# A change to a kernel

A Trainium2 kernel in raw Bass. Each change is traced through the code before it is run; then its result is given, and at the end why.

## The inputs

From the reference program:

~~~python
D_MODEL = 1024
BATCH = 1
SEQ = 512
DEPTH = 2
HEAD_DIM = 64
N_HEADS_A = 8
N_HEADS_B = 8
WIDTH_A = N_HEADS_A * HEAD_DIM
WIDTH_B = N_HEADS_B * HEAD_DIM
DILATED_CONFIGS = ((128, 1), (512, 4), (2048, 16))
SEG = 128
Q_BLOCK = 128
RET_HEADS = 4
RET_QK_DIM = D_MODEL // RET_HEADS
RET_V_DIM = 2 * D_MODEL // RET_HEADS
RET_CHUNK = 128
MLP_HIDDEN = 4 * D_MODEL
RMS_EPS = 1e-6
GN_EPS = 1e-6
EVEN_IN = 3 * WIDTH_A + 3 * WIDTH_B + N_HEADS_B
ODD_IN = 6 * D_MODEL
N_EVEN = (DEPTH + 1) // 2
N_ODD = DEPTH // 2
kernel_name = "hybrid_dilated_fox_retention_trunk"
_drawn_inputs = setup_inputs
def setup_inputs(seed: int = 0) -> dict:
    key = jax.random.key(seed)
    ks = jax.random.split(key, 12)
    f32 = jnp.float32
    out_scale = (2.0 * DEPTH) ** -0.5
    def dense(k, shape, fan_in, scale=1.0):
        return jax.random.normal(k, shape, f32) * (scale * fan_in ** -0.5)
    return {
        "x": jax.random.normal(ks[0], (BATCH, SEQ, D_MODEL), f32),
        "norm_mix_g": 1.0 + 0.02 * jax.random.normal(ks[1], (DEPTH, D_MODEL), f32),
        "norm_ffn_g": 1.0 + 0.02 * jax.random.normal(ks[2], (DEPTH, D_MODEL), f32),
        "even_w_in": dense(ks[3], (N_EVEN, D_MODEL, EVEN_IN), D_MODEL),
        "even_b_f": 2.0 + 0.5 * jax.random.normal(ks[4], (N_EVEN, N_HEADS_B), f32),
        "even_w_out": dense(ks[5], (N_EVEN, WIDTH_A + WIDTH_B, D_MODEL), WIDTH_A + WIDTH_B, out_scale),
        "odd_w_in": dense(ks[6], (N_ODD, D_MODEL, ODD_IN), D_MODEL),
        "odd_w_out": dense(ks[7], (N_ODD, 2 * D_MODEL, D_MODEL), 2 * D_MODEL, out_scale),
        "ffn_w_in": dense(ks[8], (DEPTH, D_MODEL, MLP_HIDDEN), D_MODEL),
        "ffn_w_out": dense(ks[9], (DEPTH, MLP_HIDDEN, D_MODEL), MLP_HIDDEN, out_scale),
        "final_g": 1.0 + 0.02 * jax.random.normal(ks[10], (D_MODEL,), f32),
    }
def setup_inputs(seed=0):
    import zlib
    import numpy as np
    out = dict(_drawn_inputs(seed))
    spreads = {}
    factors = {'norm_mix_g': 3.677, 'norm_ffn_g': 3.289, 'final_g': 2.927}
    for name, (base, spread) in spreads.items():
        noise = np.random.default_rng([zlib.crc32(name.encode()), seed]).standard_normal(out[name].shape)
        drawn = base * np.exp(spread * noise) if base else spread * noise
        out[name] = jnp.asarray(drawn.astype(out[name].dtype))
    for name, factor in factors.items():
        out[name] = (out[name] * factor).astype(out[name].dtype)
    return out
~~~

## The kernel

This version passes the check below. Parts that the changes do not touch are left out, as marked.

~~~python
from contextlib import ExitStack
import numpy as np
import concourse.bass as bass
from concourse import mybir
F32 = mybir.dt.float32
F32R = mybir.dt.float32r
BF16 = mybir.dt.bfloat16
ALU = mybir.AluOpType
ACT = mybir.ActivationFunctionType
P = 128
S = 512
D = 1024
TT = S // P
KT = D // P
# ... lines 15 to 20 left out
CHUNKS = HID // D
EPS = 1e-6
PASSES = ((0, 0), (0, 1), (1, 0))
# ... lines 24 to 47 left out
SECTION = {section: n for n, section in enumerate(SECTIONS)}
# ... lines 49 to 55 left out
USE = {key: n for n, key in enumerate(USES)}
PRODUCT_COUNT = {key: n for n, key in enumerate(k for k in USES if k[0] != "qk")}
SUM_COUNT = {section: 16 * n + 16 for n, section in enumerate(x for x in SECTIONS if x[0] != "qk")}
TILES = {}
for _n, _section in enumerate(SECTIONS):
# ... lines 61 to 87 left out
    if norm in (0, 2):
# ... lines 89 to 120 left out
def e_bank(j):
    return j if j < 4 else j % 2
# ... lines 123 to 131 left out
STEPS = {7: [(0, None, None, None)],
         8: [(1, 0, None, None)],
         9: [(2, 1, 0, None)],
         10: [(3, 2, 1, None)],
         11: [(4, 3, 2, 0)],
         12: [(5, 4, 3, None)],
         13: [(6, 5, 4, 1)],
         14: [(7, 6, 5, None)],
         15: [(None, 7, 6, 2)],
         16: [(None, None, 7, None)],
         17: [(None, None, None, 3)],
         18: [(8, None, None, None)],
         19: [(9, 8, None, None)],
         21: [(10, 9, 8, None)],
         22: [(11, 10, 9, None)],
         23: [(12, 11, 10, 4)],
# ... lines 148 to 154 stand in the diff
OFF = {3: 0, 2: 512, 1: 896, 0: 1152}
def pt_count(h, u):
    mine = [v for v in range(3) if PT_BY_SCALAR[v] == PT_BY_SCALAR[u]]
    return PT_BY_SCALAR[u], len(mine) * h + mine.index(u) + 1
def out_bank(j):
    return {27: 2, 28: 3}.get(j, j % 2)
def value_order(h):
    return (3, 2, 1, 0) if h % 2 else (0, 1, 2, 3)
def trunk(nc, x_in, norm_mix_g, norm_ffn_g, even_w_in, even_b_f, even_w_out, odd_w_in, odd_w_out,
          ffn_w_in, ffn_w_out, final_g, c_ident, c_causal, c_delta, c_lncount, c_decay, out, negc_dram):
    gains = [norm_mix_g[0:1, :], norm_ffn_g[0:1, :], norm_mix_g[1:2, :], norm_ffn_g[1:2, :],
             final_g.rearrange("(a d) -> a d", a=1)]
    x_tiles = x_in.rearrange("b (t p) d -> (b t) p d", p=P)
# ... lines 168 to 172 left out
    with ExitStack() as ctx:
        def sb(name, shape, dt=F32):
            return ctx.enter_context(nc.sbuf_tensor(name, shape, dt))
        def sem(name):
            return ctx.enter_context(nc.semaphore(name))
# ... lines 178 to 181 left out
        x = sb("x", [P, TT, D])
        h_at = nc.sbuf_base
        hT = [sb(f"hT_{part}", [P, KT, S], F32R) for part in ("hi", "lo")]
        arena_r_at = nc.sbuf_base
        arena_r = sb("arena_r", [P, 16, S], F32R)
        gain = sb("gain", [P, D])
        arena_at = nc.sbuf_base
        arena = sb("arena", [P, 10752])
        x_q = nc.alloc_sbuf_tensor_at("x_q", [P, TT * D], F32R, offset=x_at)
        arena_q = nc.alloc_sbuf_tensor_at("arena_q", [P, 10752], F32R, offset=arena_at)
        arena_f = nc.alloc_sbuf_tensor_at("arena_f", [P, KT * NFOX], F32, offset=arena_r_at)
# ... lines 193 to 195 left out
        ident = sb("ident", [P, P])
# ... lines 197 to 204 left out
        rstd = sb("rstd", [P, 4])
# ... lines 206 to 210 left out
        wf = arena_f[:, :].rearrange("p (k n) -> p k n", k=KT)
        wf_stack = arena_q[:, 4096 - GATE_COLS * KT:4096].rearrange("p (k n) -> p k n", k=KT)
        v_sb = x[:, 0:2, :].rearrange("p a (b n) -> p (a b) n", b=2)
        q_stack = arena_q[:, 0:2048].rearrange("p (s h n) -> p s h n", s=2, h=2)
        k_stack = arena_q[:, 2048:4096].rearrange("p (s h n) -> p s h n", s=2, h=2)
        k_lo = x_q[:, 2 * D:4 * D].rearrange("p (s h n) -> p s h n", s=2, h=2)
        ROWS = (slice(0, HD), slice(HD, P))
        prob = arena[:, 4096:6656].rearrange("p (s n) -> p s n", s=2)
        probT = arena[:, 6656:7936]
        table = arena[:, 7936:8960].rearrange("p (s n) -> p s n", s=2)
        delta = arena[:, 8960:9472]
        lncount = arena[:, 9472:9984]
        o_sb = arena[:, 9984:10496]
        gate = arena[0:NFOX, 4096:6144].rearrange("p (s n) -> p s n", s=4)
# ... lines 225 to 230 stand in the diff
        junk_start = arena[:, 8192:9216]
        xn_end = h_f[:, 12288:14336].rearrange("p (s n) -> p s n", s=2)
        junk_end = h_f[:, 14336:15360]
        raw = raw_tiles[:, 0:2, :].rearrange("p i (c e n) -> p (i c) e n", c=2, e=2)
        raws = [raw_tiles[:, i, :] for i in range(4)]
        hf = arena[:, 4096:8192].rearrange("p (k n) -> p k n", k=8)
        a_ring = [arena_q[:, o:o + 2048].rearrange("p (a k n) -> p a k n", a=2, k=4) for o in (8192, 0, 2048)]
        s_tmp = gain[:, :].rearrange("p (k n) -> p k n", k=4)
        LOW, HIGH = slice(0, 256), slice(256, 512)
        H_BLOCK = {A11: 0, A12: 1, A22: 3, S1: 4, S4: 5, S2: 6, S3: 7}
        H_BLOCK_A21 = 2
        def a_blocks(stage):
# ... lines 243 to 245 left out
            if stage == "odd":
                return {i: arena[:, o:o + 1024].rearrange("p (k n) -> p k n", k=4)
# ... lines 248 to 251 left out
        def a_source(stage, op):
            blocks = a_blocks(stage)
            return {A11: blocks["11"], A12: blocks["12"], A22: blocks["22"], S1: s_tmp, S2: s_tmp, S4: blocks["12"],
                    S3: blocks["21"]}[op]
        def xn_of(norm):
            return (xn, xn_start, xn_end, xn_end, xn_end)[norm]
        def panel_part(s, a, k):
            return w_slots[PAIRS[s][k // 4]][:, a, k % 4, :]
# ... lines 260 to 285 left out
        att_tmp = arena[:, 0:1024].rearrange("p (s n) -> p s n", s=2)
        y_sb = arena[:, 0:2048].rearrange("p (t n) -> p t n", t=TT)
        decay = (arena[:, 2048:2560], gain[:, 0:512])
        y_even = arena[:, 2048:4096].rearrange("p (k n) -> p k n", k=4)
        y_odd = arena[:, 8192:10240].rearrange("p (k n) -> p k n", k=4)
        third_tmp = arena[:, 1024:2048].rearrange("p (k n) -> p k n", k=4)
# ... lines 292 to 294 left out
        rv_f = arena[:, 6144:8192].rearrange("p (t n) -> p t n", t=TT)
# ... lines 296 to 298 left out
        bank = [ctx.enter_context(nc.psum_tensor(f"bank{i}", [P, 512], F32)) for i in range(8)]
        raw_landed = [sem(f"raw_landed{c}") for c in range(4)]
        hi_split = sem("hi_split")
        lo_split = sem("lo_split")
        job_done = sem("job_done")
        aev = sem("aev")
        lev = sem("lev")
        dev = sem("dev")
        x_landed = [sem(f"x_landed{t}") for t in range(TT)]
        ident_landed = sem("ident_landed")
        const_landed = sem("const_landed")
        wf_landed = sem("wf_landed")
        gain_landed = sem("gain_landed")
        first_gain = sem("first_gain")
        decay_landed = [sem(f"decay_landed{n}") for n in range(2)]
        consts_made = sem("consts_made")
        half_made = sem("half_made")
# ... lines 316 to 321 stand in the diff
        ss_ready = sem("ss_ready")
        var_ready = sem("var_ready")
        rstd_ready = sem("rstd_ready")
        xn_ready = sem("xn_ready")
        xnT_done = sem("xnT_done")
        hT_hi = sem("hT_hi")
        hT_lo = sem("hT_lo")
        gate_low = sem("gate_low")
        gate_abs = sem("gate_abs")
        gate_min = sem("gate_min")
        gate_exp = sem("gate_exp")
        gate_ln = sem("gate_ln")
        negc_ready = sem("negc_ready")
# ... lines 335 to 399 left out
        def _(sp):
            def load_x(t):
                sp.dma_start(x[:, t, :], x_tiles[t]).then_inc(x_landed[t], 16)
            def quarter(n, c, srcs):
                if n == 0:
                    pass
                else:
                    sp.wait_ge(lo_split, 4 * n + c - 3)
                for e, src in enumerate(srcs):
# ... lines 409 to 411 left out
                    sp.dma_start(dst, src).then_inc(raw_landed[c], 16)
            def plain(w, r0, c0):
                return [w[bass.ds(r0 + P * k, P), bass.ds(c0, 512)] for k in range(KT)]
            def query_key(w, c0, width):
                return [w[P * k:P * k + P, bass.ds(c0, 2 * width)].rearrange("p (w n) -> p w n", w=2)[:, :, 0:256]
                        for k in range(KT)]
            def panel(n, srcs):
                for c in range(4):
                    quarter(n, c, srcs[2 * c:2 * c + 2])
            def e_panel(n):
                kind, i = E_PANELS[n]
                if kind == "v":
                    return plain(w_even, 0, 3 * WA * i + 2 * WA)
                if kind == "qk":
# ... lines 426 to 433 stand in the diff
            load_x(1)
            for c in range(2, 4):
                quarter(0, c, first[2 * c:2 * c + 2])
            load_x(2)
            load_x(3)
            with nc.allow_non_contiguous_dma(reason="eight biases, one a partition"):
                for dst, src in ((causal, c_causal), (delta, c_delta), (lncount, c_lncount),
                                 (bias_f[:, :], even_b_f.rearrange("a f -> f a"))):
                    sp.dma_start(dst, src).then_inc(const_landed, 16)
            sp.dma_start(wf[:, :, :], w_even[:, 6 * WA:6 * WA + NFOX].rearrange("(k p) n -> p k n", p=P)
                         ).then_inc(wf_landed, 16)
            for n in range(1, PAN_O):
                panel(n, e_panel(n))
            sp.wait_ge(pv_done, NHEAD)
            for t in range(TT):
                load_x(t)
            def split_done(key, half):
                sp.wait_ge(m_lo, 2 * USE[key] + half + 1)
            def added_by(section, values, half):
                for value in values:
                    sp.wait_ge(t_made[value][half], SUM_COUNT[section])
            def tile_free(key, half):
                kind, n, part = key
                if (kind, n) == ("mlp", 0):
                    tile = load_tile(key)
                    if tile < 2:
                        sp.wait_ge(lo_split, 4 * (PAN_O - 1) + 2 * tile + half + 1)
                    else:
                        sp.wait_ge(job_done, JOB_O - 4)
# ... lines 463 to 475 left out
            def block_in(key):
# ... lines 477 to 479 left out
                for half in range(2):
                    tile_free(key, half)
                    dst = raws[tile][:, 1024 * half:1024 * half + 1024].rearrange("p (k n) -> p k n", k=2)
                    if kind == "qk":
                        r0 = 512 * k + 256 * half
                        for kk in range(2):
                            src = w_odd[r0 + P * kk:r0 + P * kk + P, 0:2 * D].rearrange("p (w n) -> p w n", w=2)
                            sp.dma_start(dst[:, kk].rearrange("p (w n) -> p w n", w=2),
# ... lines 488 to 493 left out
                    elif kind == "vg":
                        w, r0, c0 = w_odd, 512 * k, 2 * D + 2 * D * c + 512 * n
# ... lines 496 to 498 left out
                    sp.dma_start(dst, src).then_inc(m_landed[2 * tile + half], 16)
            for section in SECTIONS:
                for part in loads_of(*section):
                    block_in((*section, part))
            for t in range(TT - 1):
                sp.wait_ge(xn_ready, 16 + t + 1)
                sp.dma_start(out_tiles[token_tile(4, t)], xn_end[:, t % 2, :]).then_inc(out_saved[t % 2], 16)
            for f in range(2):
                half = slice(512 * f, 512 * f + 512)
                sp.wait_ge(xn_ready, 16 + TT + f)
                sp.dma_start(out_tiles[token_tile(4, TT - 1)][:, half], xn_end[:, 1, half]).then_inc(out_saved[1], 16)
            sp.wait_ge(out_saved[0], 16 * 2)
            sp.wait_ge(out_saved[1], 16 * 3)
# ... lines 512 to 519 stand in the diff
                        else:
                            pe.wait_ge(hT_lo, ht_count(norm, t - 2, b))
                    dst = bank[4 + 2 * (t % 2) + b]
                    for k in range(4):
                        mm = pe.transpose(dst[:, P * k:P * k + P],
                                          xn_of(norm)[:, t % 2, P * (4 * b + k):P * (4 * b + k) + P], ident[:, :])
                    mm.then_inc(xnT_done, 1)
            def first_stage(g, i):
                layer, use = g // CHUNKS, first_use(g, i)
                norm = 2 * layer + 1
                op, value = FIRST[i]
                first = (FIRST_X, FIRST_Z, FIRST_Y, FIRST_Y, FIRST_X, FIRST_X, FIRST_X)[i]
                if g % CHUNKS == 0:
                    if op in (S1, S4, S2, S3):
                        pe.wait_ge(hs_lo, 4 * (norm - 1) + (S1, S4, S2, S3).index(op) + 1)
                    else:
                        pe.wait_ge(hT_lo, ht_count(norm, *{A11: (1, 0), A12: (1, 1), A22: (3, 1)}[op]))
                for b in range(2):
# ... lines 538 to 554 left out
                    elif i == 2:
                        if g % CHUNKS:
                            pe.wait_ge(p_added, added(g - 1, 3, b))
                        else:
                            pe.wait_ge(hT_hi, ht_count(norm, 2, 1))
# ... lines 560 to 565 left out
                    for m in range(2):
# ... lines 567 to 570 left out
                        for k in range(4):
                            if b == 0 and m == 0 and k % 2 == 0:
                                pe.wait_ge(m_lo, 2 * use + k // 2 + 1)
                            for n, (p, q) in enumerate(PASSES):
# ... lines 575 to 580 left out
            def second_stage(g, i, t, turned=None):
# ... lines 582 to 589 left out
                else:
                    pe.wait_ge(hT_hi, ht_count(2 * (g // CHUNKS) + 1, 3, 1))
                if t == 0:
                    pe.wait_ge(a_lo, 7 * g + i + 1)
                for k in range(4):
# ... lines 595 to 601 left out
                    for n, (a, b) in enumerate(PASSES):
                        mm = pe.matmul(bank[first + t][:, :], a_ring[a_slot(g, i)][:, a, k, P * t:P * t + P],
                                       w_slots[use_slot(use)][:, b, k, :],
                                       start=(starts and k == 0 and n == 0), stop=(k == 3 and n == 2), skip_group_check=True)
                mm.then_inc(p_done, 1)
            def mlp(g):
                for i in range(7):
                    first_stage(g, i)
                for i in range(7):
                    for t in range(2):
                        if g == CHUNKS - 1 and i == 6:
                            second_stage(g, i, t, t)
                        else:
                            second_stage(g, i, t)
            def keep_busy(count):
                for _ in range(count):
                    pe.matmul(bank[3][:, :], zeros[:, 0:P], zeros, start=True, stop=True)
# ... lines 619 to 624 stand in the diff
                if ready > 0:
                    pe.wait_ge(logit_ready, ready)
                if u == 0:
                    pe.wait_ge(lev, e_lev(e_job_of(h // 2, 1)))
                dst = bank[2 + q % 2]
                col = 0
                head, st = h % 2, (h // 2) % 2
                fox = h >= 8
                if h == 0 and u == 0:
                    pe.wait_ge(k_zeros, 2)
                if h == 8 and u == 0:
                    pe.wait_ge(consts_made, 2)
                for tb in UNITS[u]:
# ... lines 638 to 651 left out
            def turn_prob(h, u):
# ... lines 653 to 658 left out
                for tb in UNITS[u]:
                    for s in range(tb + 1):
                        mm = pe.transpose(dst[:, col:col + P], prob[:, h % 2, OFF[tb] + P * s:OFF[tb] + P * s + P],
                                          ident[:, :])
# ... lines 663 to 678 left out
            def turn_output(pair):
# ... lines 680 to 682 left out
                for t in range(TT):
                    mm = pe.transpose(bank[7][:, P * t:P * t + P], o_sb[:, P * t:P * t + P], ident[:, :])
                mm.then_inc(oT_done, 1)
            def out_part(j, ks):
                n = 6 + (j - e_first_job(6)) // 4
                w, t = (n + 1) % 2, (j - e_first_job(6)) % 4
                for k in ks:
                    if t == 0 and k % 2 == 0:
                        pe.wait_ge(lo_split, 4 * n + k // 2 + 1)
                    if j == e_first_job(6):
                        pe.wait_ge(oT_lo, k + 1)
                    for i, (a, b) in enumerate(PASSES):
                        mm = pe.matmul(bank[out_bank(j)][:, :], oT[a][:, k, P * t:P * t + P], panel_part(w, b, k),
                                       start=(k == 0 and i == 0), stop=(k == KT - 1 and i == 2))
                if ks[-1] == KT - 1:
                    mm.then_inc(job_done, 1)
            def e_job_free(j):
                if j < 2:
                    return
                p = {29: 25, 30: 26}.get(j, j - 2)
                if p == GATE_JOB:
                    pe.wait_ge(dev, 1)
                elif p < 4 or 17 <= p < 21:
                    pe.wait_ge(aev, e_aev(p))
                elif p < 25:
# ... lines 708 to 713 stand in the diff
                for k in (2 * c, 2 * c + 1):
                    for i, (a, b) in enumerate(PASSES):
                        mm = pe.matmul(bank[e_bank(q)][:, :], hT[a][:, k, P * q:P * q + P], panel_part(1, b, k),
                                       start=(k == 0 and i == 0), stop=(k == KT - 1 and i == 2))
# ... lines 718 to 725 stand in the diff
                value_part(q, c)
            turn_xn(0, 2)
            value_part(0, 3)
            turn_xn(0, 3)
            value_part(1, 3)
            for q in (2, 3):
                for c in range(4):
                    value_part(q, c)
            def project(j, k, stat, mov):
                if k == 0:
                    e_job_free(j)
                for i, (a, b) in enumerate(PASSES):
                    mm = pe.matmul(bank[e_bank(j)][:, :], stat(k, a), mov(k, b), start=(k == 0 and i == 0),
                                   stop=(k == KT - 1 and i == 2))
                if k == KT - 1:
# ... lines 741 to 743 left out
            for k in range(KT):
                mm = pe.matmul(bank[GATE_JOB % 2][0:GATE_COLS, :], wf_stack[:, k, :], hT[0][:, k, :],
                               start=(k == 0), stop=(k == KT - 1))
                if k < KT - 1:
                    for kk in (k, KT - 1) if k == 0 else (k,):
                        pe.matmul(bank[GATE_JOB % 2][0:NFOX, :], wf_stack[:, kk, 0:NFOX], hT[1][:, kk, :],
                                  start=False, stop=False)
            mm.then_inc(job_done, 1)
            def k_tile(j, k):
# ... lines 753 to 761 left out
                if q == 0 and k % 2 == 0:
                    pe.wait_ge(lo_split, 4 * n + k // 2 + 1)
                if E_PANELS[n][0] == "v":
                    project(j, k, lambda k, a: hT[a][:, k, P * q:P * q + P], lambda k, b: panel_part(w, b, k))
                else:
                    c = 256 * (q % 2) + P * (q // 2)
                    project(j, k, lambda k, a: panel_part(w, a, k)[:, c:c + P], lambda k, b: hT[b][:, k, :])
# ... lines 769 to 779 left out
            def beside(steps, jobs_k):
                pieces = 10 * len(steps)
                for i, (j, k) in enumerate(jobs_k):
# ... lines 783 to 785 left out
            for j in range(GATE_JOB + 1, 25):
                beside(STEPS.get(j - 1, []), [(j, k) for k in range(KT)])
# ... lines 788 to 795 left out
            for j in range(25, 29):
                out_part(j, range(EARLY_KT, KT))
            for j in range(29, 33):
                e_job_free(j)
                out_part(j, range(KT))
# ... lines 801 to 807 left out
            def qk_part(h, q, part, tokens, waits):
                use = USE["qk", h, part]
                first = QK_BANK[q]
                for k in range(4):
                    if waits:
                        w_ready(use, k)
                    for i, (a, b) in enumerate(PASSES):
# ... lines 815 to 822 left out
            def first_qk():
                pe.wait_ge(hT_lo, HT_BASE[2] + 4)
# ... lines 825 to 835 left out
                pe.wait_ge(hT_lo, HT_BASE[2] + 8)
# ... lines 837 to 842 left out
            def r_qk(h):
                for n, q in enumerate((0, 1, 2, 3) if h == 2 else (2, 3, 0, 1)):
# ... lines 845 to 854 left out
            def r_scores(h):
                for s in range(4):
# ... lines 857 to 861 left out
                    for k in range(2):
                        for i, (a, b) in enumerate(PASSES):
# ... lines 864 to 867 left out
            def value_gate(h, i, tiles=range(2)):
# ... lines 869 to 873 left out
                for b in tiles:
# ... lines 875 to 890 left out
                    for k in range(4):
                        if b == 0:
                            w_ready(use, k)
                        for n, (p, q) in enumerate(PASSES):
# ... lines 895 to 899 left out
            def r_values(h, t):
# ... lines 901 to 903 left out
                for s in range(t + 1):
                    pe.wait_ge(v_lo, 4 * h + s + 1)
                    o = ATT_OFF[s] + P * (t - s)
                    for i, (a, b) in enumerate(PASSES):
# ... lines 908 to 910 left out
            def r_turn(h):
                for k in range(4):
                    for t in range(4):
                        if k == 0:
                            pe.wait_ge(y_ready, 4 * h + t + 1)
                        mm = pe.transpose(bank[4 + k][:, P * t:P * t + P], y_sb[:, t, P * k:P * k + P], ident[:, :])
                    mm.then_inc(yT_done, 1)
            def turn_tile(h, t):
                pe.wait_ge(y_ready, 4 * h + 3 - t + 1)
                for k in range(4):
                    mm = pe.transpose(bank[4 + t][:, P * k:P * k + P], y_sb[:, t, P * k:P * k + P], ident[:, :])
                mm.then_inc(yT_done, 1)
            TURNS = {(0, 0, 0): 3, (0, 0, 6): 2, (0, 1, 3): 1, (1, 0, 2): 0}
            def out_product(p, i, t):
# ... lines 925 to 937 left out
                for m, (k, n) in enumerate(order):
# ... lines 939 to 952 left out
                    a, b = PASSES[n]
# ... lines 954 to 984 left out
        def _(act):
            def split(n, c, slot, first_job=None):
# ... lines 987 to 989 left out
                nc.scalar.activation(panel_quarter(slot, 0, c), raw[:, c], ACT.Copy).then_inc(hi_split, 1)
# ... lines 991 to 1012 left out
            def half_sum():
# ... lines 1014 to 1016 left out
                nc.scalar.activation(junk_end[:, 512:D], x[:, token_tile(4, TT - 1), 512:D], ACT.Square,
                                     accum_out=ssum[:, 0:1]).then_inc(half_square, 1)
            def hT_parts(norm, t):
                for b in range(2):
                    act.wait_ge(xnT_done, 8 * norm + 2 * t + b + 1)
                    c = P * token_tile(norm, t)
                    nc.scalar.activation(hT[0][:, 4 * b:4 * b + 4, c:c + P],
                                         bank[4 + 2 * (t % 2) + b][:, :].rearrange("p (k n) -> p k n", k=4),
                                         ACT.Copy).then_inc(hT_hi, 1)
            def turned_hi(norm, t, b):
                tile = token_tile(norm, t)
                c = P * (tile % 2)
                nc.scalar.activation(h_ops[:, 2 * (tile // 2) + b, 0, :, c:c + P],
                                     bank[4 + 2 * (t % 2) + b][:, :].rearrange("p (k n) -> p k n", k=4),
                                     ACT.Copy).then_inc(hT_hi, 1)
            def h_parts(norm, t):
                for b in range(2):
# ... lines 1034 to 1039 left out
                    nc.scalar.activation(f32_block(norm, t, b), src, ACT.Copy).then_inc(h_copied, 1)
            def h_sum_hi(norm, op):
                act.wait_ge(s_made, sums_of(norm) + (S1, S2, S4, S3).index(op) + 1)
                nc.scalar.activation(h_ops[:, H_BLOCK[op], 0], a_source("odd" if norm in (2, 3) else 0, op),
                                     ACT.Copy).then_inc(hs_hi, 1)
            def use_hi(key, half):
# ... lines 1046 to 1054 left out
                nc.scalar.activation(w_flat(use_slot(use), 0, half), raws[tile][:, 1024 * half:1024 * half + 1024],
                                     ACT.Copy).then_inc(m_hi, 1)
# ... lines 1057 to 1064 left out
            def part_copy(g, n, b):
# ... lines 1066 to 1073 left out
                nc.scalar.activation(hidden_part(j, b, tokens), pair_of(first, b), ACT.Copy).then_inc(part_copied[n], 1)
# ... lines 1075 to 1090 left out
            def operand_hi(g, i):
# ... lines 1092 to 1100 left out
                nc.scalar.activation(a_ring[a_slot(g, i)][:, 0], a_source(1, op), ACT.Copy).then_inc(a_hi, 1)
# ... lines 1102 to 1173 left out
            def norm_tiles(norm):
# ... lines 1175 to 1178 left out
                h_parts(norm, 0)
                if norm == 1:
                    square_sum(norm, 2)
                    h_parts(norm, 1)
                else:
                    h_parts(norm, 1)
                    square_sum(norm, 2)
                square_sum(norm, 3)
                w_hi_both(stage, 1)
                w_hi(stage, 2, 0)
                h_parts(norm, 2)
                turned_hi(norm, 2, 1)
# ... lines 1191 to 1197 stand in the diff
            square_sum(0, 1)
            split(0, 2, 1)
            hT_parts(0, 1)
            split(0, 3, 1)
            square_sum(0, 2)
            square_sum(0, 3)
            hT_parts(0, 2)
            hT_parts(0, 3)
            act.wait_ge(wf_landed, 16)
            nc.scalar.activation(wf_stack[:, :, 0:32].rearrange("p k (a n) -> p k a n", a=4),
                                 wf.rearrange("p k (a n) -> p k a n", a=1).to_broadcast([P, KT, 4, NFOX]),
                                 ACT.Copy).then_inc(wf_hi, 1)
            def exps(h, tbs):
# ... lines 1211 to 1218 left out
            def output_hi(pair):
                act.wait_ge(oT_done, pair + 1)
                nc.scalar.activation(oT[0][:, pair, :], bank[7][:, :], ACT.Copy).then_inc(oT_hi, 1)
            def copy_turned(g, u):
                act.wait_ge(ptT_done, 3 * g + u + 1)
                o, n = OFF[UNITS[u][0]], (512, 384, 384)[u]
                nc.scalar.activation(probT[:, o:o + n], bank[4 + (3 * g + u) % 2][:, 0:n],
                                     ACT.Copy).then_inc(pt_s, 1)
# ... lines 1227 to 1234 left out
            for n, (kind, i) in enumerate(E_PANELS):
                for q in range(4):
# ... lines 1237 to 1241 left out
                    if kind == "v":
                        act.wait_ge(job_done, j + 1)
                        if i == 0:
                            act.wait_ge(xn_ready, 2)
                        if i == 1:
                            act.wait_ge(pv_done, 8)
                        nc.scalar.activation(v_sb[:, q, :], bank[e_bank(j)][:, :], ACT.Copy).then_inc(aev, 1)
                    if kind == "qk":
# ... lines 1250 to 1254 left out
                        for head, own in enumerate(ROWS):
                            if which == 0:
                                last = nc.scalar.activation(q_stack[own, st, head, :], src[own, :], ACT.Copy,
                                                            scale=HD ** -0.5)
                            else:
                                for rows in ROWS:
                                    last = nc.scalar.activation(k_stack[rows, st, head, :], src[own, :], ACT.Copy)
# ... lines 1262 to 1264 left out
                if n == 0:
                    act.wait_ge(job_done, GATE_JOB + 1)
                    nc.scalar.activation(gate[:, 2, :], bank[GATE_JOB % 2][32:GATE_COLS, :], ACT.Copy
# ... lines 1268 to 1278 left out
            def r_qk_hi(h, q):
                act.wait_ge(qk_done, 4 * h + q + 1)
                src = bank[QK_BANK[q]]
                nc.scalar.activation(rq_parts[:, 0, q // 2, q % 2, :], src[:, :], ACT.Copy).then_inc(qk_hi, 1)
            def r_att_hi(h, s):
                o, n = ATT_OFF[s], S - P * s
                act.wait_ge(att_prod, 4 * h + s + 1)
                nc.scalar.activation(att_parts[:, 0, o:o + n], att_tmp[:, s % 2, 0:n], ACT.Copy).then_inc(att_hi, 1)
            def r_scale(h, t):
# ... lines 1288 to 1290 left out
                nc.scalar.activation(y_sb[:, t, :], y_sb[:, t, :], ACT.Copy,
                                     scale=gn_rstd[:, t:t + 1]).then_inc(y_ready, 1)
            def turned_copy(h, n):
# ... lines 1294 to 1299 left out
                nc.scalar.activation(dst, src, ACT.Copy).then_inc(y_copied, 1)
            def out_operand_hi(p, i):
# ... lines 1302 to 1314 left out
                nc.scalar.activation(out_ring[i % 3][0], a_source("out", op), ACT.Copy).then_inc(oa_hi, 1)
            def third_part_hi():
                act.wait_ge(third_made, 1)
                act.wait_ge(qk_done, 4 * RH)
                nc.scalar.activation(h_ops[:, H_BLOCK_A21, 0], third_tmp, ACT.Copy).then_inc(third_hi, 1)
            def vg_copy(h, n, b):
# ... lines 1321 to 1328 left out
                nc.scalar.activation(dst, bank[first + b][:, :], ACT.Copy).then_inc(vg_copied[n], 1)
            def r_v_hi(h, t):
# ... lines 1331 to 1336 left out
                nc.scalar.activation(rv_parts[0][:, t, :], src, ACT.Copy).then_inc(v_hi, 1)
# ... lines 1338 to 1340 left out
            def r_head(h):
                vg = [("vg", h, v) for _, v in FIRST]
                if h == 0:
                    h_sum_hi(2, S1)
                    use_hi_both(vg[0])
                    for q, op in enumerate((S4, S2, S3)):
# ... lines 1347 to 1440 left out
        def _(dve):
            def split(n, c, slot):
                dve.wait_ge(hi_split, 4 * n + c + 1)
                nc.vector.tensor_tensor(panel_quarter(slot, 1, c), raw[:, c], panel_quarter(slot, 0, c).bitcast(F32),
                                        ALU.subtract).then_inc(lo_split, 1)
            def variance(norm, t):
                dve.wait_ge(ss_ready, 4 * norm + t + 1)
                if norm == 4 and t == TT - 1:
                    nc.vector.tensor_tensor(ssum[:, t:t + 1], ssum[:, t:t + 1], ssum[:, 0:1],
                                            ALU.add).then_inc(sum_joined, 1)
                    dve.wait_ge(sum_joined, 1)
                nc.vector.tensor_scalar(var[:, t:t + 1], ssum[:, t:t + 1], 1.0 / D, EPS, ALU.mult,
                                        ALU.add).then_inc(var_ready, 1)
            def normed(norm, t):
                if t == 0:
# ... lines 1456 to 1462 stand in the diff
                if norm == 4 and t >= 2:
                    dve.wait_ge(out_saved[t % 2], 16)
                halves = 2 if norm == 4 and t == TT - 1 else 1
                for f in range(halves):
# ... lines 1467 to 1474 stand in the diff
                    nc.vector.tensor_tensor(hT[1][:, 4 * b:4 * b + 4, c:c + P],
                                            bank[4 + 2 * (t % 2) + b][:, :].rearrange("p (k n) -> p k n", k=4),
                                            hi, ALU.subtract).then_inc(hT_lo, 1)
            def h_parts(norm, t):
                for b in range(2):
                    if norm == 2 or t < 2 or b == 1:
                        dve.wait_ge(h_copied, 8 * (norm - 1) + 2 * t + b + 1)
                        dve.wait_ge(hT_hi, ht_count(norm, t, b))
                        tile = token_tile(norm, t)
                        block, c = 2 * (tile // 2) + b, P * (tile % 2)
                        nc.vector.tensor_tensor(h_ops[:, block, 1, :, c:c + P], f32_block(norm, t, b),
                                                h_ops[:, block, 0, :, c:c + P].bitcast(F32),
                                                ALU.subtract).then_inc(hT_lo, 1)
# ... lines 1488 to 1490 left out
                nc.vector.tensor_tensor(v, bank[parity][:, :], v, ALU.add).then_inc(dev, 1)
            def use_lo(key, half):
                use = USE[key]
                dve.wait_ge(m_hi, 2 * use + half + 1)
                nc.vector.tensor_tensor(w_flat(use_slot(use), 1, half),
                                        raws[use_tile(key)][:, 1024 * half:1024 * half + 1024],
                                        w_flat(use_slot(use), 0, half).bitcast(F32), ALU.subtract).then_inc(m_lo, 1)
            def use_lo_both(key):
                use_lo(key, 0)
                use_lo(key, 1)
            def w_lo(stage, i, half):
                use_lo(("mlp", stage, VALUES[stage % 2][i]), half)
# ... lines 1503 to 1512 stand in the diff
            split(0, 3, 1)
            norm_of(2)
            norm_of(3)
            hT_parts(0, 2)
            hT_parts(0, 3)
            dve.wait_ge(ident_landed, 16)
            dve.wait_ge(const_landed, 16 * 4)
            nc.vector.tensor_copy(ident_bf[:, :], ident[:, :]).then_inc(consts_made, 1)
            nc.vector.tensor_copy(causal_bf[:, :], causal).then_inc(consts_made, 1)
            dve.wait_ge(wf_hi, 1)
            nc.vector.tensor_tensor(wf_stack[:, :, 32:GATE_COLS], wf, wf_stack[:, :, 0:NFOX].bitcast(F32),
                                    ALU.subtract).then_inc(wf_lo, 1)
# ... lines 1525 to 1549 left out
            def normalise(pair):
# ... lines 1551 to 1559 left out
                nc.vector.tensor_tensor(o_sb.rearrange("p (k n) -> p k n", k=8),
                                        bank[6][:, :].rearrange("p (k n) -> p k n", k=8),
                                        rden[:, :].rearrange("p (k o) -> p k o", o=1).to_broadcast([P, 8, HD]),
                                        ALU.mult).then_inc(o_norm, 1)
# ... lines 1564 to 1577 left out
            for n, (kind, i) in enumerate(E_PANELS):
                for q in range(4):
# ... lines 1580 to 1582 left out
                    if kind == "qk":
# ... lines 1584 to 1586 left out
                        for head, own in enumerate(ROWS):
                            if which == 0:
                                last = nc.vector.scalar_tensor_tensor(
                                    out=q_stack[ROWS[1 - head], st, head, :], in0=src[own, :], scalar=HD ** -0.5,
                                    in1=q_stack[own, st, head, :].bitcast(F32), op0=ALU.mult, op1=ALU.subtract)
# ... lines 1592 to 1603 left out
                    if kind == "out" and i == 1:
                        variance(1, q)
# ... lines 1606 to 1616 left out
                if n == 0:
# ... lines 1618 to 1622 left out
                    nc.vector.scalar_tensor_tensor(out=gate[:, 1, :], in0=gate[:, 0, :], scalar=-1.0, in1=gate[:, 0, :],
                                                   op0=ALU.mult, op1=ALU.max).then_inc(gate_abs, 1)
# ... lines 1625 to 1642 left out
            def h_sum(norm, which):
                if which == S1:
                    dve.wait_ge(h_copied, 8 * norm)
                    dve.wait_ge(xn_ready, 4 * norm + 4)
# ... lines 1647 to 1693 left out
            def mlp(g):
# ... lines 1695 to 1770 left out
                variance(norm, 0)
                add_product(g, 5, 0)
                normed(norm, 0)
                variance(norm, 1)
# ... lines 1775 to 1783 left out
                else:
                    variance(norm, 2)
                add_product(g, 6, 1)
                if norm == 2:
                    use_lo(("qk", 0, 1), 1)
                    variance(norm, 2)
                normed(norm, 2)
                variance(norm, 3)
# ... lines 1792 to 1802 left out
            def att_product(h, s):
# ... lines 1804 to 1815 left out
                nc.vector.tensor_tensor(att_tmp[:, s % 2, 0:n], bank[s % 2][:, 0:n], decay[h % 2][:, 0:n],
                                        ALU.mult).then_inc(att_prod, 1)
# ... lines 1818 to 1822 left out
            def r_norm(h):
# ... lines 1824 to 1833 left out
                for t in range(4):
# ... lines 1835 to 1845 left out
                    nc.vector.scalar_tensor_tensor(out=y_sb[:, t, :], in0=bank[4 + t][:, :], scalar=gn_mv[:, t, 0:1],
                                                   in1=y_sb[:, t, :], op0=ALU.subtract,
                                                   op1=ALU.mult).then_inc(y_part, 1)
# ... lines 1849 to 1858 left out
            def out_gated(h, n):
                t = value_order(h)[n]
                dve.wait_ge(g_ready, 4 * h + 4)
                nc.vector.scalar_tensor_tensor(out=y_sb[:, t, :], in0=bank[4 + t][:, :], scalar=gn_mv[:, t, 0:1],
                                               in1=y_sb[:, t, :], op0=ALU.subtract,
                                               op1=ALU.mult).then_inc(y_part, 1)
# ... lines 1865 to 1977 left out
            def r_out(p):
# ... lines 1979 to 2035 left out
                variance(3, 0)
# ... lines 2037 to 2040 left out
                variance(3, 1)
# ... lines 2042 to 2049 left out
                variance(3, 2)
                normed(3, 2)
                w_lo(2 * CHUNKS, 1, 0)
                w_lo(2 * CHUNKS, 1, 1)
                variance(3, 3)
                normed(3, 3)
                h_parts(3, TT - 2)
            for h in range(RH):
                r_head(h)
                if h % 2:
                    r_out(h // 2)
            for g in range(CHUNKS, 2 * CHUNKS):
                mlp(g)
        @block.gpsimd
        def _(pool):
            nc.gpsimd.memset(arena[:, 10496:10752], 0.0).then_inc(zeros_made, 1)
            nc.gpsimd.memset(half_neg[:, :], -0.5).then_inc(half_made, 1)
            def load_gain(norm):
                pool.wait_ge(xn_ready, 4 * norm)
                if norm == 3:
                    pool.wait_ge(oa_lo, 7 + 5)
                if norm in (2, 4):
                    pool.wait_ge(a_lo, 7 * (CHUNKS * (norm // 2) - 1) + 5)
                pool.dma_start(gain[:, :], gains[norm].to_broadcast([P, D])).then_inc(gain_landed, 16)
            def inv_std(norm, tiles=range(TT)):
                for t in tiles:
                    pool.wait_ge(var_ready, 4 * norm + t + 1)
                    nc.gpsimd.tensor_tensor(rstd[:, t:t + 1], var[:, t:t + 1], half_neg[:, :],
                                            ALU.pow).then_inc(rstd_ready, 1)
            pool.wait_ge(half_made, 1)
            inv_std(0)
            load_gain(1)
            for head, own in enumerate(ROWS):
                nc.gpsimd.memset(k_lo[ROWS[1 - head], :, head, :].bitcast(F32), 0.0).then_inc(k_zeros, 1)
                pool.wait_ge(k_zeros, head + 1)
            for h in range(8):
# ... lines 2086 to 2089 left out
                nc.gpsimd.tensor_scalar(table[:, h % 2, :], delta, -(2.0 ** -(h + 1)), None,
                                        ALU.mult).then_inc(table_tmp, 1)
# ... lines 2092 to 2098 left out
            for h in range(8, 16):
                pool.wait_ge(logit_ready, 4 * (h - 1))
                pool.dma_start(table[:, h % 2, :], negc_dram[h - 8:h - 7, :].to_broadcast([P, S])
# ... lines 2102 to 2145 left out
            def gn_inv_std(h):
                for n, t in enumerate(value_order(h)):
# ... lines 2148 to 2175 left out
def constants():
# ... lines 2177 to 2187 left out
    return {"c_ident": eye, "c_causal": causal, "c_delta": np.maximum(dist, 0).astype(np.float32),
            "c_lncount": lncount, "c_decay": decay.astype(np.float32)}
def kernel(**inputs):
# ... lines 2191 to 2198 left out
    args.append(nc.dram_tensor("out_0", (1, S, D), F32, kind="ExternalOutput").ap())
# ... lines 2200 to 2203 left out
~~~

## The check

Each version is built for the chip and then run in the instruction-level simulator with its race detector on. The run must end, and the outputs must be finite and agree with the reference within bounds. A version can fail by a data race, a semaphore race, a deadlock, NaN or inf, wrong values, a read of memory that it has not written, or a refusal by the build. The simulator fills memory that was never written with NaN and refuses most reads of bytes that still belong to an earlier tile.

## Change 1, to the kernel above

~~~diff
--- before.py
+++ after.py
@@ -148,7 +148,7 @@
          24: [(13, 12, 11, None), (14, 13, 12, 5), (15, 14, 13, None)]}
 TAIL = [(None, 15, 14, 6), (None, None, 15, None), (None, None, None, 7)]
 EARLY_KT = 6
-WARM_UP = 15
+WARM_UP = 7
 PT_BY_SCALAR = (False, False, True)
 UNITS = ((3,), (2,), (1, 0))
 ORDER = (3, 2, 1, 0)
@@ -225,6 +225,8 @@
         negc = o_sb[0:NFOX, :]
         causal = table[:, 0, 0:P]
         zeros = arena[:, 10496:10752].bitcast(BF16)
+        gain_rows = arena[0:KT, 6144:6272]
+        gain_cols = arena[:, 6272:6280]
         xn = arena[:, 4096:6144].rearrange("p (s n) -> p s n", s=2)
         junk = arena[:, 6656:7680]
         xn_start = h_f[:, 4096:6144].rearrange("p (s n) -> p s n", s=2)
@@ -316,6 +318,11 @@
         half_square = sem("half_square")
         sum_joined = sem("sum_joined")
         zeros_made = sem("zeros_made")
+        gain_turned = sem("gain_turned")
+        gain_col = sem("gain_col")
+        gain_spread = sem("gain_spread")
+        gain_copied = sem("gain_copied")
+        xn_half = sem("xn_half")
         k_zeros = sem("k_zeros")
         wf_hi = sem("wf_hi")
         wf_lo = sem("wf_lo")
@@ -426,8 +433,6 @@
                     return query_key(w_even, 3 * WA * (i // 2) + 256 * (i % 2), WA)
                 return plain(w_eout, 0, 512 * i)
             load_x(0)
-            sp.dma_start(gain[:, :], gains[0].to_broadcast([P, D])).then_inc(first_gain, 16)
-            sp.dma_start(ident[:, :], c_ident).then_inc(ident_landed, 16)
             first = e_panel(0)
             quarter(0, 0, first[0:2])
             quarter(0, 1, first[2:4])
@@ -512,8 +517,13 @@
         @block.tensor
         def _(pe):
             def turn_xn(norm, t):
-                pe.wait_ge(xn_ready, 4 * norm + t + 1)
+                if norm or t:
+                    pe.wait_ge(xn_ready, 4 * norm + t + 1)
                 for b in range(2):
+                    if norm == 0 and t == 0:
+                        pe.wait_ge(*((xn_half, 1) if b == 0 else (xn_ready, 1)))
+                    if norm == 0 and t == 1:
+                        pe.wait_ge(gain_copied, 2)
                     if t >= 2:
                         if norm >= 1:
                             pe.wait_ge(h_copied, 8 * (norm - 1) + 2 * (t - 2) + b + 1)
@@ -619,6 +629,16 @@
             pe.wait_ge(zeros_made, 1)
             keep_busy(WARM_UP)
             pe.wait_ge(ident_landed, 16)
+            pe.wait_ge(first_gain, 16)
+            pe.transpose(bank[2][:, 0:KT], gain_rows, ident[0:KT, 0:KT]).then_inc(gain_turned, 1)
+            keep_busy(2)
+            pe.wait_ge(gain_col, 1)
+            for k in range(KT):
+                mm = pe.transpose(bank[6 + k // 4][:, P * (k % 4):P * (k % 4) + P],
+                                  gain_cols[:, k:k + 1].to_broadcast([P, P]), ident[:, :])
+                if k % 4 == 3:
+                    mm.then_inc(gain_spread, 1)
+            keep_busy(4)
             def scores_unit(h, u):
                 q = 3 * h + u
                 ready = ((4 * h - 1), 4 * h, 4 * h + 1)[u]
@@ -708,6 +728,17 @@
                     pe.wait_ge(lev, e_lev(p))
                 else:
                     pe.wait_ge(dev, 1 + p - 24)
+            def first_part():
+                pe.wait_ge(hi_split, 1)
+                pe.wait_ge(hT_hi, 1)
+                for i, (a, b) in enumerate(PASSES):
+                    if a == 0 and b == 1:
+                        pe.wait_ge(lo_split, 1)
+                    elif a == 1:
+                        pe.wait_ge(hT_lo, 1)
+                    for k in range(2):
+                        pe.matmul(bank[e_bank(0)][:, :], hT[a][:, k, 0:P], panel_part(1, b, k),
+                                  start=(k == 0 and i == 0), stop=False)
             def value_part(q, c):
                 pe.wait_ge(lo_split, c + 1)
                 pe.wait_ge(hT_lo, 2 * q + 1 + c // 2)
@@ -718,8 +749,8 @@
                 if c == 3:
                     mm.then_inc(job_done, 1)
             turn_xn(0, 0)
-            keep_busy(WARM_UP // 2)
-            value_part(0, 0)
+            keep_busy(2)
+            first_part()
             value_part(0, 1)
             turn_xn(0, 1)
             for q, c in ((0, 2), (1, 0), (1, 1), (1, 2)):
@@ -1191,7 +1222,12 @@
                 h_parts(norm, 3)
                 w_hi(stage, 2, 1)
                 turned_hi(norm, 3, 1)
+            act.dma_start(ident[:, :], c_ident).then_inc(ident_landed, 16)
+            act.dma_start(gain_rows, gains[0].rearrange("a (k n) -> (a k) n", n=P)).then_inc(first_gain, 16)
             square_sum(0, 0)
+            for f in range(2):
+                act.wait_ge(gain_spread, f + 1)
+                nc.scalar.activation(gain[:, 512 * f:512 * f + 512], bank[6 + f][:, :], ACT.Copy).then_inc(gain_copied, 1)
             split(0, 0, 1)
             hT_parts(0, 0)
             split(0, 1, 1)
@@ -1456,7 +1492,7 @@
                     if norm:
                         dve.wait_ge(gain_landed, 16 * norm)
                     else:
-                        dve.wait_ge(first_gain, 16)
+                        dve.wait_ge(gain_copied, 1)
                 dve.wait_ge(rstd_ready, 4 * norm + t + 1)
                 if norm < 4 and t >= 2:
                     dve.wait_ge(xnT_done, 8 * norm + 2 * (t - 2) + 2)
@@ -1467,8 +1503,8 @@
                     c = slice(f * D // halves, (f + 1) * D // halves)
                     nc.vector.scalar_tensor_tensor(out=xn_of(norm)[:, t % 2, c], in0=x[:, token_tile(norm, t), c], scalar=rstd[:, t:t + 1],
                                                    in1=gain[:, c], op0=ALU.mult, op1=ALU.mult).then_inc(xn_ready, 1)
-            def hT_parts(norm, t):
-                for b in range(2):
+            def hT_parts(norm, t, blocks=range(2)):
+                for b in blocks:
                     dve.wait_ge(hT_hi, ht_count(norm, t, b))
                     c = P * token_tile(norm, t)
                     hi = hT[0][:, 4 * b:4 * b + 4, c:c + P].bitcast(F32)
@@ -1503,10 +1539,25 @@
             def norm_of(t):
                 variance(0, t)
                 normed(0, t)
-            norm_of(0)
+            def first_half():
+                dve.wait_ge(gain_copied, 1)
+                dve.wait_ge(rstd_ready, 1)
+                nc.vector.scalar_tensor_tensor(out=xn[:, 0, 0:512], in0=x[:, 0, 0:512], scalar=rstd[:, 0:1],
+                                               in1=gain[:, 0:512], op0=ALU.mult, op1=ALU.mult).then_inc(xn_half, 1)
+            def second_half():
+                dve.wait_ge(gain_copied, 2)
+                nc.vector.scalar_tensor_tensor(out=xn[:, 0, 512:D], in0=x[:, 0, 512:D], scalar=rstd[:, 0:1],
+                                               in1=gain[:, 512:D], op0=ALU.mult, op1=ALU.mult).then_inc(xn_ready, 1)
+            dve.wait_ge(first_gain, 16)
+            dve.wait_ge(gain_turned, 1)
+            nc.vector.tensor_copy(gain_cols, bank[2][:, 0:KT]).then_inc(gain_col, 1)
+            variance(0, 0)
+            first_half()
+            second_half()
             split(0, 0, 1)
-            hT_parts(0, 0)
+            hT_parts(0, 0, (0,))
             split(0, 1, 1)
+            hT_parts(0, 0, (1,))
             norm_of(1)
             split(0, 2, 1)
             hT_parts(0, 1)
~~~

### Trace

1. Diff in order.
 - `WARM_UP` goes from 15 to 7.
 - New views `gain_rows` (arena rows 0..7, columns 6144:6272) and `gain_cols` (columns 6272:6280).
 - Five new semaphores.
 - SP loses its loads of `gain` and `ident`.
 - `turn_xn` gets waits on `xn_half`, `xn_ready` and `gain_copied`.
 - PE prelude adds transposes into banks 2, 6 and 7, plus `keep_busy` on bank 3.
 - `first_part` replaces `value_part(0, 0)`.
 - ACT issues two DMAs and copies banks 6 and 7 to `gain`.
 - DVE gets the `gain_cols` copy, a two-part first norm, and `hT_parts` with `blocks`.

2. Does `gain_rows` overlap anything live at the start? `xn` is 4096:6144, `junk` is 6656:7680, `causal` begins at 7936, and `zeros` is 10496:10752. `wf_stack` ends at 4096. Columns 6144:6280 lie between `xn` and `junk`. The printed later users (`prob` 4096:6656, `hf`, `rv_f`) come after PE matmuls whose completions are awaited. The base of `raw_tiles` is left out; nothing printed puts it in these columns.

3. First transpose. The DMA source `gains[0].rearrange("a (k n) -> (a k) n", n=P)` is [8,128], equal to `gain_rows`. PE waits `ident_landed` 16 and `first_gain` 16, each raised by one DMA. `pe.transpose(bank[2][:, 0:KT], gain_rows, ident[0:KT, 0:KT])` contracts over 8 partitions and yields [128,8], with element (n,k) = g[128k+n]. All of its bytes are written: 8 rows by 128, and the full `ident`.

4. DVE then waits `gain_turned` 1 and copies bank 2 to `gain_cols`, fp32, one PSUM input. Meanwhile PE runs `keep_busy(2)` on bank 3, another bank, so there is no collision. PE's next write to bank 2 comes after `pe.wait_ge(gain_col, 1)`.

5. Spread. For k = 0, the input is `gain_cols[:, 0:1].to_broadcast([P, P])`, so in[p,m] = g[p]. The output in.T @ ident gives out[m,n] = g[n] on every partition m, at bank 6 columns 0:128. For k = 3 it is columns 384:512, then `gain_spread` 1. k = 4..7 fill bank 7 and raise it to 2. That is the row gain broadcast over partitions. Is a zero-step operand legal? It steps one row in dim 0 and 0 within the partition, which an element-step pair expresses; the Trainium skill's TensorE page even allows weight column steps of -1023 to 1024 under fast load. The data are fp32, as is the output.

6. ACT waits `gain_spread` 1 and copies bank 6 to gain 0:512 while PE may write bank 7: different banks, hence safe under the PSUM collision rule. Then it takes bank 7 while PE uses bank 3 and, in `turn_xn(0, 0)`, bank 4. Next PE use of 6 and 7: `turn_xn(0, 1)`, dst = bank[6+b], behind `pe.wait_ge(gain_copied, 2)`. That closes the reuse.

7. First norm. `variance(0, 0)` needs `ss_ready` 1, which ACT gives before its gain waits. Pool raises `rstd_ready` to 1. `first_half` waits `gain_copied` 1 and reads gain 0:512; `second_half` waits 2 and reads 512:1024. `rstd` was awaited just before on the same queue. PE b = 0 reads xn columns 0:512 after `xn_half` 1; b = 1 reads 512:1024 after `xn_ready` 1. Boundaries agree.

8. Count of `xn_ready`: one from `second_half`, then t = 1, 2, 3 give 4. `load_gain(1)` waits 4, so the constants stay right. Its DMA overwrites `gain` after all DVE reads, and DVE itself had passed `gain_copied` 2, so ACT's writes are ordered before too. `normed(0, 1)` skips the t == 0 branch but DVE has already waited for 2. The edited `gain_copied, 1` in `normed` is never reached for norm 0, since t = 0 is now done by the halves.

9. Could the engines lock? ACT issues both DMAs before any wait. PE: `zeros_made` (Pool, no wait), DMAs, transpose. DVE: copy, `gain_col`. PE: spread. ACT: `square_sum(0, 0)` with x tile 0, gain copies, split(0,0), then `hT_parts(0, 0)` waiting `xnT_done` 1 and 2. DVE: halves, which unlock both transposes. DVE split(0,0) needs `hi_split` 1, available. `hT_parts(0, 0, (0,))` needs `hT_hi` 1. DVE split(0,1) needs `hi_split` 2, which ACT gives after `xnT_done` 2; PE reaches that without needing `lo_split`. No cycle.

10. `first_part`. It reads `hT[0][:, k, 0:P]` for k = 0, 1 after `hT_hi` 1 (block 0 holds k 0..3) and `panel_part(1, 0, k)` after `hi_split` 1 (quarter 0 holds k 0, 1). i = 1 uses b = 1 after `lo_split` 1; i = 2 uses a = 1 after `hT_lo` 1. Six products, the same as `value_part(0, 0)` would make. Start is set only at i = 0, k = 0, so bank 0 is cleared once. `keep_busy` touches bank 3 alone.

11. Do the next parts still wait correctly with the new DVE order? `value_part(0, 1)` needs `lo_split` 2 and `hT_lo` 1: k = 2, 3 are in block 0, fine. `value_part(0, 2)` needs `hT_lo` 2, raised by `hT_parts(0, 0, (1,))`. Increment order stays b = 0 then b = 1, so `turn_xn(0, 2)` waiting for `ht_count(0, 0, b)` means the same blocks. Stop falls at c = 3 with `job_done`.

12. Bank 3 later takes value job q = 3, with start at k = 0, after all dummy matmuls on the same in-order engine. Bank 2 takes q = 2 likewise, after `gain_col`.

13. Moved loads. DVE still waits `ident_landed` 16 before `ident_bf`; PE waits it before its first transpose. `first_gain` has one incrementer, and both PE and DVE wait for the full 16. The new semaphores each have one incrementing engine, and thresholds follow its queue order. The full semaphore total is left out.

14. Weighing. No fault was found. The riskiest new access is the reuse of banks 6 and 7 by `turn_xn(0, 1)` after ACT's read, closed by `pe.wait_ge(gain_copied, 2)`. Remaining doubts are the builder's view of the zero-step transpose operand and the unseen arena users. The forecast is that it passes.

Verdict before the run: it passes the check (chance of passing: 87 in 100).

### Result

The version passed the check. It also gave the right result on a Trainium2 chip.

## Why change 1 passed

A near version failed with a data race:

~~~text
RaceCondition: Single-core race (core 0)
WRITE(arena) without proper synchronization with prior op READ(arena) which is PE instruction #7, but this WRITE is only synchronized with PE instructions through #0. The current op is SDMA packets on HWDGE queue of SP (qSPDynamicHW) engines 0,1,2,3,4,5,6,7,8,9,10,11,12,13,14,15 (#14 on engine 0).
Prior Instruction I-715 :  PE Matmult out=[dt.float32@bank7_set:[[512, 128], [1, 512]]] in=[dt.float32@arena_set+9984:[[10752, 1], [1, 512]], dt.float32@arena_set+7936:[[10752, 1], [1, 128]]] start_tensor_calc=True stop_tensor_calc=True tile_size=(32, 128) tile_position=(0, 0)  update:S[gain_spread]++1
[cut]
~~~

From that version to this one (the hunks that bear on the fault; 9 others are left out):

~~~diff
--- before.py
+++ after.py
@@ -227,6 +226,6 @@
         causal = table[:, 0, 0:P]
         zeros = arena[:, 10496:10752].bitcast(BF16)
-        gain_row = arena[0:1, 9472:10496]
-        ones_row = arena[0:1, 7936:8064]
+        gain_rows = arena[0:KT, 6144:6272]
+        gain_cols = arena[:, 6272:6280]
         xn = arena[:, 4096:6144].rearrange("p (s n) -> p s n", s=2)
         junk = arena[:, 6656:7680]
@@ -432,7 +433,5 @@
                     return query_key(w_even, 3 * WA * (i // 2) + 256 * (i % 2), WA)
                 return plain(w_eout, 0, 512 * i)
-            sp.dma_start(gain_row, gains[0]).then_inc(first_gain, 16)
             load_x(0)
-            sp.dma_start(ident[:, :], c_ident).then_inc(ident_landed, 16)
             first = e_panel(0)
             quarter(0, 0, first[0:2])
@@ -624,12 +628,16 @@
                     pe.matmul(bank[3][:, :], zeros[:, 0:P], zeros, start=True, stop=True)
             pe.wait_ge(zeros_made, 1)
-            keep_busy(SPREAD_AT)
-            pe.wait_ge(ones_made, 1)
+            keep_busy(WARM_UP)
+            pe.wait_ge(ident_landed, 16)
             pe.wait_ge(first_gain, 16)
-            for f in range(2):
-                mm = pe.matmul(bank[6 + f][:, :], ones_row, gain_row[:, 512 * f:512 * f + 512], start=True, stop=True)
-            mm.then_inc(gain_spread, 1)
-            keep_busy(WARM_UP - SPREAD_AT)
-            pe.wait_ge(ident_landed, 16)
+            pe.transpose(bank[2][:, 0:KT], gain_rows, ident[0:KT, 0:KT]).then_inc(gain_turned, 1)
+            keep_busy(2)
+            pe.wait_ge(gain_col, 1)
+            for k in range(KT):
+                mm = pe.transpose(bank[6 + k // 4][:, P * (k % 4):P * (k % 4) + P],
+                                  gain_cols[:, k:k + 1].to_broadcast([P, P]), ident[:, :])
+                if k % 4 == 3:
+                    mm.then_inc(gain_spread, 1)
+            keep_busy(4)
             def scores_unit(h, u):
                 q = 3 * h + u
@@ -2091,5 +2115,4 @@
         def _(pool):
             nc.gpsimd.memset(arena[:, 10496:10752], 0.0).then_inc(zeros_made, 1)
-            nc.gpsimd.memset(ones_row, 1.0).then_inc(ones_made, 1)
             nc.gpsimd.memset(half_neg[:, :], -0.5).then_inc(half_made, 1)
             def load_gain(norm):
~~~

The easiest break is where the staged gain sits in `arena`. SP issues the loads of `causal`, `delta` and `lncount` with no wait on PE, so they may write 7936:8064, 8960:9472 and 9472:9984 while the prelude still reads. The line that keeps this right is `gain_rows = arena[0:KT, 6144:6272]`, with `gain_cols` at 6272:6280. Both miss those ranges, as well as `xn`, `junk` and `zeros`. The first printed view over them is `prob` (4096:6656). Its ordering rests partly on left-out lines.

The near version put `ones_row` at 7936:8064, exactly `causal`, and `gain_row` at 9472:10496, over `lncount`. Its message names the PE matmul reading `arena_set+9984` (the second half) and `arena_set+7936`, and an SP DMA numbered 14. Counted from 0, with the printed calls, that DMA is likely the `causal` load, and the only constant range this matmul reads is 7936:8064. The first matmul's read of `lncount` bytes would be a second overlap (not run on its own). The rule, that a write must be ordered after an earlier read of the same bytes, comes from the message.

The other risk is reuse of banks 6 and 7. `pe.wait_ge(gain_copied, 2)` holds the next transposes until ACT has read both.

The trace in hindsight. Step 2 decided it: it places 6144:6280 clear of `xn`, `junk` and `causal`. It does not name the unwaited constant loads that make the placement matter. Step 5 leans on the column-step range of fast weight load, which the skill's TensorE page limits to non-fp32 weights, so it does not support an fp32 operand; the build and the pass settle that doubt, and the chip result agrees. Step 2 rested on left-out lines for `raw_tiles` and the ordering of later users, and step 11 on the body of `ht_count`; the pass settles these for the simulator, and the semaphore total of step 13 too.

To carry over. When a prelude stages data in a shared arena, compare its exact columns with every early DMA destination issued without a wait, including constants that are loaded long before they are used.
